# A change to a kernel

A Trainium2 kernel in raw Bass. Each change is traced through the code before it is run; then its result is given, and at the end why.

## The inputs

From the reference program:

~~~python
D_MODEL = 1024
BATCH = 1
SEQ = 512
DEPTH = 2
MIX_WIDTH = D_MODEL
MLA_HEADS = 8
MLA_NOPE_DIM = 64
MLA_ROPE_DIM = 32
MLA_V_DIM = 64
MLA_Q_LORA = 384
MLA_KV_LORA = 256
MLA_WIDTH = MLA_HEADS * MLA_V_DIM
ROPE_THETA = 10000.0
Q_BLOCK = 128
CONV_CH = MIX_WIDTH - MLA_WIDTH
CONV_GROUPS = 8
CONV_K = 31
IN_COLS = MLA_Q_LORA + MLA_KV_LORA + MLA_ROPE_DIM + 2 * CONV_CH
D_FF = 2816
FFN_CONV_K = 3
EPS = 1e-6
DEPTH_2 = 1
HEAD_DIM = 64
N_HEADS = D_MODEL // HEAD_DIM
NSA_HEADS = N_HEADS // 2
SWA_HEADS = N_HEADS - NSA_HEADS
NSA_KV = 2
NSA_GROUP = NSA_HEADS // NSA_KV
SWA_KV = 2
SWA_GROUP = SWA_HEADS // SWA_KV
MIX_WIDTH_2 = (NSA_HEADS + SWA_HEADS) * HEAD_DIM
SWA_WINDOW = 128
NSA_WINDOW = 512
CMP_LEN = 32
CMP_STRIDE = 16
CMP_HIDDEN = 256
SLC_BLOCK = 64
SLC_TOPK = 16
NSA_BRANCHES = 3
BAND_QBLOCK = 128
SLC_QCHUNK = 64
CONV_WIDTH = 3
RMS_EPS = 1e-6
NEG = -1e30
BIG = 1e9
IN_WIDTH = int(sum(IN_SIZES))
IN_SPLITS = [int(v) for v in np.cumsum(IN_SIZES)[:-1]]
def setup_inputs(seed=0):
    out = dict(first_inputs(seed))
    for name, value in second_inputs(seed + 1).items():
        if name != "x":
            out[name + "_2"] = value
    return out
def setup_inputs(seed=0):
    import zlib
    import numpy as np
    out = dict(_drawn_inputs(seed))
    spreads = {}
    factors = {'g_mix': 5.745,
     'g_q': 8.0,
     'g_kv': 8.0,
     'g_conv_ln': 4.236,
     'b_conv_ln': 3.011,
     'g_ffn': 3.615,
     'b_dw_ffn': 2.997,
     'swa_sinks_2': 5.153,
     'conv_b_2': 3.495,
     'b_dw_conv': 3.233}
    for name, (base, spread) in spreads.items():
        noise = np.random.default_rng([zlib.crc32(name.encode()), seed]).standard_normal(out[name].shape)
        drawn = base * np.exp(spread * noise) if base else spread * noise
        out[name] = __import__('jax').numpy.asarray(drawn.astype(out[name].dtype))
    for name, factor in factors.items():
        out[name] = (out[name] * factor).astype(out[name].dtype)
    return out
~~~

## The kernel

This version passes the check below. Parts that the changes do not touch are left out, as marked.

~~~python
import concourse.bass as bass
from concourse import mybir
from contextlib import ExitStack, contextmanager
import numpy as np
P = 128
D, SEQ, DEPTH = 1024, 512, 2
KD = D // P
NT = SEQ // P
EPS = 1e-6
H, NOPE, ROPE, VD = 8, 64, 32, 64
HQ = NOPE + ROPE
QL, KVL = 384, 256
KQ, KKV = QL // P, KVL // P
CCH = D - H * VD
KC = CCH // P
TAPS = 31
PAD = TAPS // 2
SCALE1 = HQ ** -0.5
FF = 2816
KF = FF // P
RAW = 4
SPL = 2
SLAB = 1024
S_IN = 0
S_UQ = S_IN + 2 * KC + KQ + KKV + 1
S_UKV = S_UQ + H
S_O = S_UKV + KVL // P
S_UP = S_O + KD
S_DN = S_UP + 2 * KF
DN_K = (6, 6, 5, 5)
SLABS = S_DN + 4 * KD
GROUPS = SLABS // RAW
assert SLABS % RAW == 0 and sum(DN_K) == KF
Q_CQ = KQ + 1
Q_CKV = Q_CQ + KKV + 1
Q_VAR = Q_CKV + KC + 1
Q_O = Q_VAR + KD + 1
Q_DN = Q_O + KD + 1
IN_ORDER = [("a", 0), ("g", 0), ("a", 1), ("g", 1), ("a", 2), ("g", 2),
            ("c", 0), ("c", 1), ("c", 2), ("c", 3), ("c", 4), ("r", 0), ("a", 3), ("g", 3)]
C_GMIX, C_GFFN, C_GQ, C_GKV, C_BCONV, C_GLN, C_BLN, C_BFFN, C_W0 = 0, 8, 16, 19, 21, 25, 29, 33, 77
C_CONV = 128
C_W1, C_W2 = 256, 300
LCOLS = 384
C2 = LCOLS * DEPTH
H2, HD2, KV2 = 8, 64, 2
CL, CS, CHID = 32, 16, 256
NC = (SEQ - CL) // CS + 1
C2_APRE, C2_APOST, C2_NSA, C2_SWA, C2_FPRE, C2_FPOST, C2_FIN, C2_BFFN = (
    C2, C2 + 8, C2 + 16, C2 + 20, C2 + 24, C2 + 32, C2 + 40, C2 + 48)
C2_W0, C2_W1, C2_W2, C2_PE = C2 + 128, C2 + 172, C2 + 256, C2 + 300
ROPED = [("kc", 0, 512), ("ks", 0, 768), ("kw", 0, 1024), ("kx", 0, 1816)] + \
    [("qn", j, j * P) for j in range(4)] + [("qx", j, 1304 + j * P) for j in range(4)]
T_ORDER = [("vc", 0, 640)] + ROPED + [("gate", 0, 1280)]
V_COLS = (896, 1152, 1944)
NG = 3 * H2
S2_V = len(T_ORDER)
S2_CMP = S2_V + KD // 2
assert S2_CMP - S2_V == RAW
XM = 66
JS = CL // 2
S2_O = S2_CMP + 2 * JS // 4
S2_UP = S2_O + KD
S2_DN = S2_UP + 2 * KF
G2 = DEPTH * GROUPS
SC_CMP, SC_SLC, SC_WIN, SC_SWA = range(4)
STEPS2 = [(b, h, t) for b in (SC_SWA, SC_SLC, SC_WIN) for h in range(H2) for t in range(NT)]
K_EYE, K_SWAP, K_DIAG, K_PREV, K_CMP, K_ROWV, K_INVF, K_TURN, K_SIGN, K_COS, K_SIN = (
    0, 128, 256, 384, 512, 512 + NT * NC, 637, 638, 639, 640, 1152)
KCOLS = 1664
class Tally:
    def __init__(self, sem, before, per):
        self.sem, self.before, self.per = sem, before, per
    def at(self, layer, n):
        return layer * self.per + (n + self.before)
class Link:
    def __init__(self, eng, sem):
        self.eng, self.sem, self.base, self.n, self.total = eng, sem, 0, 0, 0
    def __call__(self, ins):
        self.n += 1
        self.total += 1
        ins.then_inc(self.sem, 1)
        self.eng.wait_ge(self.sem, self.base + self.n)
    @contextmanager
    def loop(self, trips, per):
        outer, before = self.base + self.n, self.total
        with self.eng.Fori(0, trips) as i:
            self.base, self.n = i * per + outer, 0
            yield i
            assert self.total - before == per, (self.total - before, per)
        self.base, self.n, self.total = outer + trips * per, 0, before + trips * per
def build(nc, A, out):
    f32, f32r, bf16, i32 = mybir.dt.float32, mybir.dt.float32r, mybir.dt.bfloat16, mybir.dt.int32
    ALU, ACT, AX = mybir.AluOpType, mybir.ActivationFunctionType, mybir.AxisListType
    ctx = ExitStack()
    with ctx:
        def sb(name, shape, dt=f32):
            return ctx.enter_context(nc.sbuf_tensor(name, shape, dt))
        def sem(name):
            return ctx.enter_context(nc.semaphore(name))
        x = sb("x", [P, KD, SEQ])
        H_HI = -(-nc.sbuf_base // 32) * 32
        h_hi = sb("h_hi", [P, KD, SEQ], f32r)
        h_lo = sb("h_lo", [P, KD, SEQ], f32r)
        raw = sb("raw", [P, RAW, SLAB])
        w_hi = sb("w_hi", [P, SPL, SLAB], f32r)
        w_lo = sb("w_lo", [P, SPL, SLAB], f32r)
        const = sb("const", [P, KCOLS])
        cols = sb("cols", [P, C2 + LCOLS])
# ... lines 110 to 116 left out
        rstd = sb("rstd", [P, 2, SEQ])
        eye_b = sb("eye_b", [P, P], bf16)
        diag_b = sb("diag_b", [P, P], bf16)
        prev_b = sb("prev_b", [P, P], bf16)
        nmax = sb("nmax", [P, 4])
# ... lines 122 to 130 left out
        ARENA = 88 * 1024
        A0 = -(-nc.sbuf_base // 32) * 32
        sb("arena", [P, ARENA // 4 + 8])
        def at(name, shape, off, dt=f32):
            n = int(np.prod(shape[1:])) * 4
            assert off + n <= ARENA, (name, off + n)
            return nc.alloc_sbuf_tensor_at(name, shape, dt, offset=A0 + off)
        KB = 1024
# ... lines 139 to 180 left out
        bank = [ctx.enter_context(nc.psum_tensor(f"bank{i}", [P, SEQ], f32)) for i in range(8)]
        STAT = bank[7]
        C_B = ((bank[4], bank[5]), (bank[3], bank[7]))
        S_B, T_B, O_B, Y_B = (bank[4], bank[5], bank[3]), (bank[6], bank[0]), (bank[1], bank[2]), bank[7]
        raw_ready = [sem(f"raw_ready{i}") for i in range(RAW)]
        def tally(name, before=0, per=0):
            return Tally(sem(name), before, per)
# ... lines 188 to 192 left out
        setup_t = tally("setup_t")
        cols_done = tally("cols_done")
# ... lines 195 to 216 left out
        ST = H * NT
# ... lines 218 to 258 left out
        def kview(ap):
            return ap.rearrange("l (k p) n -> p (l k) n", p=P)
        d_in, d_uq, d_ukv, d_o, d_up, d_dn = (kview(A[n]) for n in ("w_in", "w_uq", "w_ukv", "w_o", "w_up", "w_down"))
        d_in2, d_out2, d_up2, d_dn2 = (kview(A[n]) for n in ("w_in_2", "w_out_2", "w_up_2", "w_down_2"))
        def rows_of(ap):
            return ap.rearrange("(r c) -> r c", c=P)
        ROWS = []
        def put(c, src):
            assert c % P + src.shape[0] <= P
            ROWS.append((rows[c % P:c % P + src.shape[0], c // P, :], src))
# ... lines 269 to 284 left out
        SWAPPED = [S_IN + 11] + [S_UQ + h for h in range(H)]
        def slot(n0, k, n):
            return raw[:, n0 % RAW, 0:k * n].rearrange("p (k n) -> p k n", k=k)
        def parts(n0, k, n):
            return tuple(w[:, n0 % SPL, 0:k * n].rearrange("p (k n) -> p k n", k=k) for w in (w_hi, w_lo))
        def split_aps(g, n0):
            whole = lambda w: w[:, n0 % w.shape[1], :]
            if isinstance(g, int):
                return [(whole, whole)]
            if S_UKV <= n0 < S_O:
                return [(lambda w: whole(w).rearrange("p (z h n) -> p z h n", h=H, z=2),
                         lambda w: whole(w).rearrange("p (h z n) -> p z h n", h=H, z=2))]
            if n0 in SWAPPED:
                k = KD if n0 < S_UQ else KQ
                at_ = lambda a, b: lambda w: w[:, n0 % w.shape[1], 0:k * P].rearrange("p (k n) -> p k n", k=k)[:, :, a:b]
                return [(at_(0, HQ), at_(0, HQ)), (at_(96, 112), at_(80, 96)), (at_(112, 128), at_(64, 80))]
            return [(whole, whole)]
        def keys_of(b, t):
            return (max(0, t - 1), min(2, t + 1)) if b == SC_SWA else (0, t + 1)
# ... lines 304 to 306 left out
            def load(g, n0, dst, src):
                if n0 != S_C0 or isinstance(g, int):
                    sp.wait_ge(lo_ready.sem, g * RAW + (n0 + (n0 == S_C0 - 1 and not isinstance(g, int)) - RAW + 1 + lo_ready.before))
                sp.dma_start(dst, src).then_inc(raw_ready[n0 % RAW], 16)
            def load_up(g, s0, i, src, k0):
                for s in range(4):
                    load(g, s0 + s, slot(s0 + s, KD, P),
                         src[:, bass.ds(k0, KD), bass.ds(i * (2 * P) + (s // 2 * P + s % 2 * FF), P)])
            def load_down(g, s0, i, src, k0):
                for s in range(8):
                    load(g, s0 + s, slot(s0 + s, DN_K[s % 4], P),
                         src[:, bass.ds(k0 + sum(DN_K[:s % 4]), DN_K[s % 4]), bass.ds(i * (2 * P) + s // 4 * P, P)])
# ... lines 319 to 327 left out
                    w = HQ if kind == "r" else P
                    load(g, S_IN + i, slot(S_IN + i, KD, P)[:, :, 0:w], d_in[:, bass.ds(L * KD, KD), c:c + w])
                for h in range(H):
                    load(g, S_UQ + h, slot(S_UQ + h, KQ, P)[:, :, 0:HQ],
                         d_uq[:, bass.ds(L * KQ, KQ), h * HQ:(h + 1) * HQ])
                for k in range(KKV):
                    load(g, S_UKV + k, slot(S_UKV + k, 1, SLAB), d_ukv[:, bass.ds(L * KKV + k, 1), :])
                for m in range(KD):
                    load(g, S_O + m, slot(S_O + m, KD, P), d_o[:, bass.ds(L * KD, KD), m * P:(m + 1) * P])
                with sp.Fori(0, KF // 2) as i:
                    load_up(g + i, S_UP, i, d_up, L * KD)
                with sp.Fori(0, KD // 2) as i:
                    load_down(g + i * 2, S_DN, i, d_dn, L * KF)
            for i, (_, _, c) in enumerate(T_ORDER):
                load(G2, i, slot(i, KD, P), d_in2[:, :, c:c + P])
            for q in range(KD // 2):
                for i, c in enumerate(V_COLS):
                    load(G2, S2_V + q, slot(S2_V + q, 2, 3 * P)[:, :, i * P:(i + 1) * P], d_in2[:, 2 * q:2 * q + 2, c:c + P])
            sp.wait_ge(x_done.sem, x_done.at(DEPTH, 0))
            for dst, t in ((w2k[:, :, 0:HD2], 0), (w2k[:, :, HD2:], 0), (w2v[:, :, :], 1)):
                sp.dma_start(dst, A["cmp_w2_2"][0, t].rearrange("(m p) n -> p m n", p=P)).then_inc(w2_ready, 16)
            for t in range(2):
                for q in range(JS // 4):
                    load(G2, S2_CMP + t * (JS // 4) + q, slot(S2_CMP + t * (JS // 4) + q, 4, CHID),
                         A["cmp_w1_2"][0, t].rearrange("(j p) n -> p j n", p=P)[:, 4 * q:4 * q + 4, :])
            for m in range(KD):
                load(G2, S2_O + m, slot(S2_O + m, KD, P), d_out2[:, :, m * P:(m + 1) * P])
            with sp.Fori(0, KF // 2) as i:
                load_up(i + G2, S2_UP, i, d_up2, 0)
            with sp.Fori(0, KD // 2) as i:
                load_down(i * 2 + G2, S2_DN, i, d_dn2, 0)
            sp.wait_ge(out_c.sem, 2 * NT)
            sp.dma_start(out[0].rearrange("(t p) d -> p t d", p=P), x_out[:, :, :]).then_inc(stored, 16)
            sp.wait_ge(stored, 16)
        @block.tensor
        def _(pe):
            mm = nc.tensor.matmul
            def mm3(o, w, m, start, stop):
                (wh, wl), (mh, ml) = w, m
                mm(o, wh, mh, start=start, stop=False)
                mm(o, wh, ml, start=False, stop=False)
                return mm(o, wl, mh, start=False, stop=stop)
            def slab_ready(g, n0):
                pe.wait_ge(lo_ready.sem, g * RAW + (n0 + 1 + lo_ready.before))
            def sums(L, src, n_ready, n_free):
                pe.wait_ge(ssq_done.sem, ssq_done.at(L, n_ready))
                if n_free is not None:
                    pe.wait_ge(rstd_done.sem, rstd_done.at(L, n_free))
                mm(STAT[:, :], ones[:, :], src, start=True, stop=True).then_inc(stat_done.sem, 1)
            pe.wait_ge(loaded[0], 16)
            pe.wait_ge(rows_ready, 16 * len(ROWS))
            for gq in range(9):
                last = nc.tensor.transpose(bank[4 + gq // 3][:, (gq % 3) * P:(gq % 3 + 1) * P], rows[:, gq, :], eye)
                if gq % 3 == 2:
                    last.then_inc(setup_t.sem, 1)
            pe.wait_ge(loaded[1], 16)
            for c in range(KD):
                if c >= 4:
                    pe.wait_ge(x_done.sem, c - 3)
                for t in range(NT):
                    last = nc.tensor.transpose(bank[c % 4][:, t * P:(t + 1) * P], x_in[:, t, c * P:(c + 1) * P], eye)
                last.then_inc(setup_t.sem, 1)
            pe.wait_ge(fixed.sem, 1)
            def up(g, L, i, s0, k0):
                for s in range(4):
                    slab_ready(g, s0 + s)
                    pe.wait_ge(z_done.sem, z_done.at(L, i * 4 + (s - 3)))
                    w = parts(s0 + s, KD, P)
                    for k in range(KD):
                        if k0 is not None:
                            pe.wait_ge(op_lo.sem, op_lo.at(L, k0 + k + 1))
                        last = mm3(bank[s][:, :], (w[0][:, k, :], w[1][:, k, :]), (h_hi[:, k, :], h_lo[:, k, :]),
                                   k == 0, k == KD - 1)
                    last.then_inc(slab_used.sem, 1)
            def down(g, L, i, s0, xn):
                for s in range(8):
                    m = s // 4
                    slab_ready(g, s0 + s)
                    if s % 4 == 0:
                        pe.wait_ge(x_done.sem, x_done.at(L, i * 2 + (xn + m - 1)))
                    kk = sum(DN_K[:s % 4])
                    pe.wait_ge(al_done.sem, al_done.at(L, kk + DN_K[s % 4]))
                    w = parts(s0 + s, DN_K[s % 4], P)
                    for k in range(DN_K[s % 4]):
                        last = mm3(bank[4 + m][:, :], (w[0][:, k, :], w[1][:, k, :]),
                                   (a_hi[:, kk + k, :], a_lo[:, kk + k, :]), kk + k == 0, kk + k == KF - 1)
                    last.then_inc(slab_used.sem, 1)
            with pe.Fori(0, DEPTH) as L:
                g = L * GROUPS
                sums(L, ssq[:, :], 0, None)
                for i, (kind, j) in enumerate(IN_ORDER):
                    slab_ready(g, S_IN + i)
                    if i >= 7:
                        was, wj = IN_ORDER[i - 7]
                        if was in "ag":
                            pe.wait_ge(u_done.sem, u_done.at(L, wj + 1))
                        else:
                            pe.wait_ge(c_copy.sem, c_copy.at(L, wj + 1))
                    w = parts(S_IN + i, KD, P)
                    for k in range(KD):
                        if i == 0:
                            pe.wait_ge(op_lo.sem, op_lo.at(L, k + 1))
                        last = mm3(bank[i % 7][:, :], (w[0][:, k, :], w[1][:, k, :]), (h_hi[:, k, :], h_lo[:, k, :]),
                                   k == 0, k == KD - 1)
                    last.then_inc(slab_used.sem, 1)
                    if i == 12:
                        sums(L, ssq[:, :], Q_CQ, 1)
                sums(L, ssq[:, :], Q_CKV, 2)
                pe.wait_ge(c_copy.sem, c_copy.at(L, KQ + KKV))
                for h in range(H):
                    slab_ready(g, S_UQ + h)
                    if h >= 4:
                        pe.wait_ge(qn_done.sem, qn_done.at(L, h - 3))
                        pe.wait_ge(qr_done.sem, qr_done.at(L, h - 3))
                    w = parts(S_UQ + h, KQ, P)
                    for k in range(KQ):
                        if h == 0:
                            pe.wait_ge(op_lo.sem, op_lo.at(L, KD + k + 1))
                        last = mm3(bank[h % 4][:, :], (w[0][:, k, :], w[1][:, k, :]), (c_hi[:, k, :], c_lo[:, k, :]),
                                   k == 0, k == KQ - 1)
                    last.then_inc(slab_used.sem, 1)
                pe.wait_ge(kr_done.sem, kr_done.at(L, 1))
                pe.wait_ge(u_done.sem, u_done.at(L, KC))
                pe.wait_ge(op_lo.sem, op_lo.at(L, KD + KQ + KKV))
                slab_ready(g, S_UKV + KKV - 1)
                w = [(w_hi[:, (S_UKV + k) % SPL, :], w_lo[:, (S_UKV + k) % SPL, :]) for k in range(KKV)]
                for i in range(H // 2):
                    if i >= 2:
                        pe.wait_ge(k_done.sem, k_done.at(L, 2 * (i - 1)))
                    for k in range(KKV):
                        last = mm3(bank[4 + i % 2][:, :], [z[:, i * P:(i + 1) * P] for z in w[k]],
                                   (c_hi[:, KQ + k, :], c_lo[:, KQ + k, :]), k == 0, k == KKV - 1)
                    last.then_inc(kp_done.sem, 1)
                pe.wait_ge(qn_done.sem, qn_done.at(L, H))
                pe.wait_ge(qr_done.sem, qr_done.at(L, H))
                for t in range(NT):
                    tok = slice(t * P, (t + 1) * P)
                    for k in range(KKV):
                        last = mm3(bank[t][:, :], (c_hi[:, KQ + k, tok], c_lo[:, KQ + k, tok]),
                                   [z[:, H * NOPE:] for z in w[k]], k == 0, k == KKV - 1)
# ... lines 468 to 471 left out
                def scores(s):
                    h, t = divmod(s, NT)
                    if s >= 3:
                        pe.wait_ge(e_done.sem, e_done.at(L, s - 2))
                    mm(S_B[s % 3][:, :], qT[0:HQ, h, t * P:(t + 1) * P], kT[0:HQ, h, :],
                       start=True, stop=True).then_inc(s_done.sem, 1)
                def turn(s):
                    pe.wait_ge(e_done.sem, e_done.at(L, s + 1))
                    if s >= 2:
                        pe.wait_ge(pt_done.sem, pt_done.at(L, s - 1))
                    for k in range(NT):
                        last = nc.tensor.transpose(T_B[s % 2][:, k * P:(k + 1) * P], pr[:, s % 3, k * P:(k + 1) * P], eye)
                    last.then_inc(t_done.sem, 1)
                def values(s):
                    h = s // NT
                    pe.wait_ge(pt_done.sem, pt_done.at(L, s + 1))
                    if s >= 2:
                        pe.wait_ge(y_done.sem, y_done.at(L, s - 1))
                    for k in range(NT):
                        last = mm(O_B[s % 2][:, 0:VD], pt[:, s % 2, k * P:(k + 1) * P], vN[:, k, h * VD:(h + 1) * VD],
                                  start=k == 0, stop=k == NT - 1)
                    last.then_inc(o_done.sem, 1)
                def y_chunk(c):
                    pe.wait_ge(y_done.sem, y_done.at(L, 2 * NT * (c + 1)))
                    if c >= 1:
                        pe.wait_ge(y_lo.sem, y_lo.at(L, c))
                    for t in range(NT):
                        last = nc.tensor.transpose(Y_B[:, t * P:(t + 1) * P], y[:, t, c * P:(c + 1) * P], eye)
                    last.then_inc(yt_done.sem, 1)
                for s in range(ST + 5):
                    if s < ST:
                        scores(s)
                    if 2 <= s < ST + 2:
                        turn(s - 2)
                    if 3 <= s < ST + 3:
                        values(s - 3)
                    if s >= 2 * NT + 4 and (s - 4) % (2 * NT) == 0:
                        y_chunk((s - 4) // (2 * NT) - 1)
                pe.wait_ge(tap_done.sem, tap_done.at(L, (KC - 1) * TAPS))
                pe.wait_ge(ptap_done.sem, ptap_done.at(L, TAPS + 1))
                pe.wait_ge(rstd_done.sem, rstd_done.at(L, 3))
                pe.wait_ge(y_lo.sem, y_lo.at(L, KC))
                for c in range(KC):
                    last = mm(STAT[:, :], ones[:, :], cacc[:, c, :], start=c == 0, stop=c == KC - 1)
                last.then_inc(stat_done.sem, 1)
                pe.wait_ge(cen_done.sem, cen_done.at(L, KC))
                sums(L, ssq[:, :], Q_VAR, None)
                for m in range(KD):
                    slab_ready(g, S_O + m)
                    if m >= 2:
                        pe.wait_ge(x_done.sem, x_done.at(L, m - 1))
                    w = parts(S_O + m, KD, P)
                    for k in range(KD):
                        if m == 0:
                            if k < KC:
                                pe.wait_ge(y_lo.sem, y_lo.at(L, k + 1))
                            else:
                                pe.wait_ge(u_lo.sem, u_lo.at(L, k - KC + 1))
                        last = mm3(bank[m % 2][:, :], (w[0][:, k, :], w[1][:, k, :]), (h_hi[:, k, :], h_lo[:, k, :]),
                                   k == 0, k == KD - 1)
                    last.then_inc(slab_used.sem, 1)
                sums(L, ssq[:, :], Q_O, 4)
                with pe.Fori(0, KF // 2) as i:
                    up(g + i, L, i, S_UP, KD + KQ + KKV)
                with pe.Fori(0, KD // 2) as i:
                    down(g + i * 2, L, i, S_DN, KD)
            N = DEPTH
            sums(N, ssq[:, :], 0, None)
            sums(N, ssq[:, :], KD + 1, 1)
            def swap_halves(r):
                pe.wait_ge(rc_done.sem, r + 2)
                if r >= 2:
                    pe.wait_ge(rope_done.sem, r - 1)
                mm(bank[4 + r % 2][:, :], const[:, K_SWAP:K_SWAP + P], tz[:, r % 2, :], start=True, stop=True)\
                    .then_inc(sw_done.sem, 1)
            for i in range(len(T_ORDER)):
                slab_ready(G2, i)
                if i >= 4:
                    pe.wait_ge(rc_done.sem, i - 3)
                w = parts(i, KD, P)
                for k in range(KD):
                    if i == 0:
                        pe.wait_ge(op_lo.sem, op_lo.at(N, k + 1))
                    last = mm3(bank[i % 4][:, :], (w[0][:, k, :], w[1][:, k, :]), (h_hi[:, k, :], h_lo[:, k, :]),
                               k == 0, k == KD - 1)
                last.then_inc(slab_used.sem, 1)
                if i >= 2:
                    swap_halves(i - 2)
            pe.wait_ge(rc_done.sem, len(T_ORDER))
            for t in range(NT):
                last = nc.tensor.transpose(bank[6][:, t * NG:(t + 1) * NG], tz[0:NG, 0, t * P:(t + 1) * P], eye[0:NG, 0:NG])
            last.then_inc(gate_mm.sem, 1)
            for q in range(KD // 2):
                slab_ready(G2, S2_V + q)
                w = parts(S2_V + q, 2, 3 * P)
                for t in range(NT):
                    tok = slice(t * P, (t + 1) * P)
                    for k in range(2):
                        kk = 2 * q + k
                        last = mm3(bank[t][:, 0:3 * P], (h_hi[:, kk, tok], h_lo[:, kk, tok]),
                                   (w[0][:, k, :], w[1][:, k, :]), kk == 0, kk == KD - 1)
                last.then_inc(slab_used.sem, 1)
            pe.wait_ge(v2_done.sem, NT)
            for t in range(2):
                pe.wait_ge(xe_l.sem, t + 1)
                for q in range(JS // 4):
                    n0 = S2_CMP + t * (JS // 4) + q
                    slab_ready(G2, n0)
                    w = parts(n0, 4, CHID)
                    for jj in range(4):
                        j = 4 * q + jj
                        last = mm3(bank[t][0:XM, 0:CHID], [z[:, t, j * 64:j * 64 + XM] for z in (xe_hi, xe_lo)],
                                   (w[0][:, jj, :], w[1][:, jj, :]), j == 0, j == JS - 1)
                    last.then_inc(slab_used.sem, 1)
            for t in range(2):
                pe.wait_ge(hn_done.sem, t + 1)
                for m in range(2):
                    last = nc.tensor.transpose(bank[4 + t][:, m * 64:m * 64 + 2 * NC], hn[0:2 * NC, t, m * P:(m + 1) * P],
                                               eye[0:2 * NC, 0:2 * NC])
                last.then_inc(ht_mm.sem, 1)
            pe.wait_ge(w2_ready, 48)
            pe.wait_ge(rope_done.sem, len(ROPED))
            pe.wait_ge(hid_done.sem, 1)
            for m in range(2):
                last = mm(bank[2][:, 0:2 * NC], w2k[:, m, :], hid[:, m, :], start=m == 0, stop=m == 1)
            last.then_inc(kv_mm.sem, 1)
            pe.wait_ge(hid_done.sem, 2)
            for v in range(KV2):
                for m in range(2):
                    last = mm(bank[3][0:NC, v * HD2:(v + 1) * HD2], hid[:, 2 + m, v * NC:(v + 1) * NC], w2v[:, m, :],
                              start=m == 0, stop=m == 1)
            last.then_inc(kv_mm.sem, 1)
            def half(h):
                return slice(h % 2 * HD2, (h % 2 + 1) * HD2)
            def cmp_scores(t):
                pe.wait_ge(kv_done.sem, 2)
                if t >= 2:
                    pe.wait_ge(cs_sub.sem, t - 1)
                for h in range(H2):
                    v = h // (H2 // KV2)
                    last = mm(C_B[t % 2][h % 2][:, h // 2 * NC:(h // 2 + 1) * NC], qn[half(h), h // 2, t * P:(t + 1) * P],
                              kcT[half(h), v * NC:(v + 1) * NC], start=True, stop=True)
                last.then_inc(cs_mm.sem, 1)
            def cmp_values(t):
                pe.wait_ge(cs_exp.sem, t + 1)
                if t == 0:
                    pe.wait_ge(gate_done.sem, 1)
                else:
                    pe.wait_ge(ct_done.sem, 2 * t)
                for h in range(H2):
                    last = nc.tensor.transpose(T_B[h // 4][0:NC, h % 4 * P:(h % 4 + 1) * P],
                                               cs[:, t % 2, h * NC:(h + 1) * NC], eye)
                    if h % 4 == 3:
                        last.then_inc(ct_mm.sem, 1)
                pe.wait_ge(ct_done.sem, 2 * (t + 1))
                if t >= 2:
                    pe.wait_ge(yc_done.sem, t - 1)
                for h in range(H2):
                    v = h // (H2 // KV2)
                    last = mm(O_B[t % 2][:, h * HD2:(h + 1) * HD2], ct[0:NC, h, :], vcn[0:NC, v * HD2:(v + 1) * HD2],
                              start=True, stop=True)
                last.then_inc(co_mm.sem, 1)
            for t in range(NT + 1):
                if t < NT:
                    cmp_scores(t)
                if t >= 1:
                    cmp_values(t - 1)
            pe.wait_ge(sinks_ready, 16)
            pe.wait_ge(yc_done.sem, NT)
            def scores2(s):
                b, h, t = STEPS2[s]
                q, k = {SC_SLC: (qn, "ks"), SC_WIN: (qn, "kw"), SC_SWA: (qx, "kx")}[b]
                k0, n = keys_of(b, t)
                if s >= 3:
                    pe.wait_ge(e_done.sem, e_done.at(N, s - 2))
                o = S_B[s % 3]
                mm(o[:, 0:n * P], q[half(h), h // 2, t * P:(t + 1) * P],
                   k2[k][half(h), h // (H2 // KV2), k0 * P:(k0 + n) * P], start=True, stop=False)
                if n == 2 and b == SC_SWA:
                    mm(o[:, 0:P], eye_b[:, :], prev_b[:, :], start=False, stop=False)
                last = mm(o[:, (n - 1) * P:n * P], eye_b[:, :], diag_b[:, :], start=False, stop=True)
                if b == SC_SWA:
                    last = mm(o[:, n * P:n * P + 1], ones[0:1, :], sinks[0:1, h:h + 1], start=True, stop=True)
                last.then_inc(s_done.sem, 1)
            def turn2(s):
                b, h, t = STEPS2[s]
                pe.wait_ge(e_done.sem, e_done.at(N, s + 1))
                if s >= 2:
                    pe.wait_ge(pt_done.sem, pt_done.at(N, s - 1))
                for k in range(keys_of(b, t)[1]):
                    last = nc.tensor.transpose(T_B[s % 2][:, k * P:(k + 1) * P], pr2[:, s % 3, k * P:(k + 1) * P], eye)
                last.then_inc(t_done.sem, 1)
            def values2(s):
                b, h, t = STEPS2[s]
                k0, n = keys_of(b, t)
                c = {SC_SLC: 0, SC_WIN: 1, SC_SWA: 2}[b] * P + h // (H2 // KV2) * HD2
                pe.wait_ge(pt_done.sem, pt_done.at(N, s + 1))
                if s >= 2:
                    pe.wait_ge(y_done.sem, y_done.at(N, s - 1))
                for k in range(n):
                    last = mm(O_B[s % 2][:, 0:HD2], pt2[:, s % 2, k * P:(k + 1) * P], v2[:, k0 + k, c:c + HD2],
                              start=k == 0, stop=k == n - 1)
                last.then_inc(o_done.sem, 1)
            for s in range(len(STEPS2) + 3):
                if s < len(STEPS2):
                    scores2(s)
                if 2 <= s < len(STEPS2) + 2:
                    turn2(s - 2)
                if s >= 3:
                    values2(s - 3)
            for c in range(KD):
                src = yn if c < KC else yw
                pe.wait_ge(ys_done.sem, NT if c < KC else 2 * NT)
                if c >= 2:
                    pe.wait_ge(y_lo.sem, y_lo.at(N, c - 1))
                for t in range(NT):
                    last = nc.tensor.transpose(bank[2 + c % 2][:, t * P:(t + 1) * P],
                                               src[:, t, c % KC * P:(c % KC + 1) * P], eye)
                last.then_inc(yt_done.sem, 1)
            for m in range(KD):
                slab_ready(G2, S2_O + m)
                if m >= 2:
                    pe.wait_ge(mix_done.sem, m - 1)
                w = parts(S2_O + m, KD, P)
                for k in range(KD):
                    if m == 0:
                        pe.wait_ge(y_lo.sem, y_lo.at(N, k + 1))
                    last = mm3(bank[m % 2][:, :], (w[0][:, k, :], w[1][:, k, :]), (h_hi[:, k, :], h_lo[:, k, :]),
                               k == 0, k == KD - 1)
                last.then_inc(slab_used.sem, 1)
            sums(N, ssq[:, :], 2 * (KD + 1), 2)
            sums(N, ssq[:, :], 3 * (KD + 1), 3)
            with pe.Fori(0, KF // 2) as i:
                up(i + G2, N, i, S2_UP, KD)
            with pe.Fori(0, KD // 2) as i:
                down(i * 2 + G2, N, i, S2_DN, 2 * KD)
            sums(N, ssq[:, :], 4 * (KD + 1), 4)
            for t in range(NT):
                for c in range(KD):
                    if t == 0:
                        pe.wait_ge(x_done.sem, x_done.at(DEPTH, 3 * KD + c + 1))
                    if c % 4 == 0 and t >= 1:
                        pe.wait_ge(out_c.sem, 2 * (t - 1) + c // 4 + 1)
                    last = nc.tensor.transpose(bank[c // 4][:, (c % 4) * P:(c % 4 + 1) * P],
                                               x[:, c, t * P:(t + 1) * P], eye)
                    if c % 4 == 3:
                        last.then_inc(out_t.sem, 1)
        @block.scalar
        def _(act):
            A_ = nc.scalar.activation
            link = Link(act, act_link)
            act.wait_ge(fixed_p.sem, 1)
            for dst, src in ROWS:
                act.dma_start(dst, src).then_inc(rows_ready, 16)
            def split(L, g, n0):
                more = 2 if isinstance(L, int) and L == DEPTH and n0 >= S2_V else 0
                act.wait_ge(raw_ready[n0 % RAW], (g + (n0 // RAW + 1 + more)) * 16)
                if n0 >= SPL:
                    act.wait_ge(slab_used.sem, g * RAW + (n0 - SPL + 1))
                for dst, src in split_aps(g, n0):
                    last = A_(dst(w_hi), src(raw), ACT.Copy)
                last.then_inc(hi_ready.sem, 1)
            def inv_root(L, n_stat, n, width):
                act.wait_ge(stat_done.sem, stat_done.at(L, n_stat))
                link(A_(rstd[:, n % 2, :], STAT[:, :], ACT.Ln, bias=epsc[:, :], scale=1.0 / width))
                A_(rstd[:, n % 2, :], rstd[:, n % 2, :], ACT.Exp, scale=-0.5).then_inc(rstd_done.sem, 1)
            def op_high(L, n, dst, c):
                act.wait_ge(op_f.sem, op_f.at(L, n + 1))
                A_(dst, tz[:, c % 4, :], ACT.Copy).then_inc(op_hi.sem, 1)
            for b in range(3):
                act.wait_ge(setup_t.sem, b + 1)
                A_(cols[:, b * 384:(b + 1) * 384], bank[4 + b][:, 0:384], ACT.Copy).then_inc(cols_done.sem, 1)
            act.wait_ge(trig_arg.sem, 1)
            A_(trig[:, :], ang[:, :], ACT.Sin).then_inc(trig_sin.sem, 1)
            act.wait_ge(cols_done.sem, 3)
            act.wait_ge(fixed.sem, 1)
            for n0 in range(SPL):
                split(0, 0, n0)
            def up(g, L, i, s0, c_w1, c_b, fn):
                for j in range(2):
                    for s in (2 * j, 2 * j + 1):
                        split(L, g, s0 + s + SPL)
                        act.wait_ge(slab_used.sem, g * RAW + (s0 + s + 1))
                        if s == 2 * j:
                            act.wait_ge(al_done.sem, al_done.at(L, i * 2 + (j - 1)))
                        ch = i * 2 + (j + (s % 2) * KF)
                        A_(tz[:, s, :], bank[s][:, :], ACT.Identity, bias=c_b(ch), scale=c_w1(ch)).then_inc(z1_done.sem, 1)
                    act.wait_ge(z_done.sem, z_done.at(L, i * 4 + (2 * j + 1)))
                    A_(tz[:, 2 * j, :], tz[:, 2 * j, :], fn).then_inc(g_done.sem, 1)
                    act.wait_ge(af_done.sem, af_done.at(L, i * 2 + (j + 1)))
                    A_(a_hi[:, bass.ds(i * 2 + j, 1), :], tz[:, 2 * j + 1:2 * j + 2, :], ACT.Copy).then_inc(ah_done.sem, 1)
# ... lines 763 to 832 left out
            N = DEPTH
# ... lines 834 to 838 left out
            def step2(n0):
                split(N, G2, n0 + SPL)
                act.wait_ge(slab_used.sem, G2 * RAW + n0 + 1)
# ... lines 842 to 936 left out
        def _(dve):
            v = nc.vector
            link = Link(dve, dve_link)
            def col(c):
                return lc[:, c:c + 1]
            def split(g, n0):
                dve.wait_ge(hi_ready.sem, g * RAW + (n0 + 1))
                for dst, src in split_aps(g, n0):
                    last = v.tensor_tensor(dst(w_lo), src(raw), dst(w_hi).bitcast(f32), ALU.subtract)
                last.then_inc(lo_ready.sem, 1)
# ... lines 947 to 967 left out
            dve.wait_ge(loaded[0], 16)
            v.tensor_copy(diag_b[:, :], const[:, K_DIAG:K_DIAG + P])
            v.tensor_copy(prev_b[:, :], const[:, K_PREV:K_PREV + P])
            v.tensor_copy(eye_b[:, :], eye).then_inc(fixed.sem, 1)
            for c in range(KD):
                dve.wait_ge(setup_t.sem, 3 + c + 1)
# ... lines 974 to 994 left out
            def up(g, L, i, s0, shifts, tap):
                for j in range(2):
                    for s in (2 * j, 2 * j + 1):
                        split(g, s0 + s + SPL)
                        dve.wait_ge(z1_done.sem, z1_done.at(L, i * 4 + (s + 1)))
                        ch = i * 2 + (j + (s % 2) * KF)
                        for n, sh in enumerate(shifts):
                            a, b = max(0, -sh), SEQ - max(0, sh)
                            ins = v.scalar_tensor_tensor(tz[:, s, a:b], bank[s][:, a + sh:b + sh], tap(n, ch), tz[:, s, a:b],
                                                         ALU.mult, ALU.add)
                            if n == 0:
                                link(ins)
                            else:
                                ins.then_inc(z_done.sem, 1)
                    dve.wait_ge(g_done.sem, g_done.at(L, i * 2 + (j + 1)))
                    dve.wait_ge(z_done.sem, z_done.at(L, i * 4 + (2 * j + 2)))
                    v.tensor_tensor(tz[:, 2 * j + 1, :], tz[:, 2 * j, :], tz[:, 2 * j + 1, :], ALU.mult).then_inc(af_done.sem, 1)
                    dve.wait_ge(ah_done.sem, ah_done.at(L, i * 2 + (j + 1)))
                    v.tensor_tensor(a_lo[:, bass.ds(i * 2 + j, 1), :], tz[:, 2 * j + 1:2 * j + 2, :],
                                    a_hi[:, bass.ds(i * 2 + j, 1), :].bitcast(f32), ALU.subtract).then_inc(al_done.sem, 1)
            def down2(g, i, splits):
                for s in range(8):
                    if s < splits:
                        split(g, S2_DN + s + SPL)
                    if s % 4 == 3:
                        dve.wait_ge(slab_used.sem, g * RAW + (S2_DN + s + 1))
                        dst = mixf[:, bass.ds(i * 2 + s // 4, 1), :].rearrange("p a n -> p (a n)")
                        v.tensor_copy(dst, bank[4 + s // 4][:, :]).then_inc(x_done.sem, 1)
            with link.loop(DEPTH, 2 + H + 2 * KF) as L:
# ... lines 1024 to 1029 left out
                taps = [0]
                def conv(n, upto=(KC - 1) * TAPS):
                    for idx in range(taps[0], min(taps[0] + n, upto)):
                        k, c = (idx // 2, idx % 2) if idx < 2 * TAPS else (idx - 2 * TAPS, 2)
                        wc = col(C_CONV + k * KC + c)
                        src = u_pad[:, c, k:k + SEQ]
                        if c == 2 and k:
                            dve.wait_ge(tap_done.sem, tap_done.at(L, idx))
                        elif k:
                            dve.wait_ge(tap_done.sem, tap_done.at(L, idx - 1))
                        if k == 0:
                            ins = v.tensor_scalar(cacc[:, c, :], src, wc, col(C_BCONV + c), ALU.mult, ALU.add)
                        else:
                            ins = v.scalar_tensor_tensor(cacc[:, c, :], src, wc, cacc[:, c, :], ALU.mult, ALU.add)
                        ins.then_inc(tap_done.sem, 1)
                    taps[0] = min(taps[0] + n, max(upto, taps[0]))
                for i, (kind, j) in enumerate(IN_ORDER):
# ... lines 1047 to 1054 left out
                        dve.wait_ge(slab_used.sem, g * RAW + (S_IN + i + 1))
                        b = bank[i % 7]
                        dve.wait_ge(u_done.sem, u_done.at(L, 3))
                        v.tensor_tensor(tz[64:96, 2, :], b[64:96, :], trig[64:96, :], ALU.mult)
                        link(v.tensor_tensor(tz[64:96, 3, :], b[96:128, :], trig[96:128, :], ALU.mult))
                        link(v.tensor_tensor(kT[64:96, 0, :], tz[64:96, 2, :], tz[64:96, 3, :], ALU.add))
                        v.tensor_copy(kT[64:96, 1:H, :], kT[64:96, 0:1, :].to_broadcast([32, H - 1, SEQ])).then_inc(kr_done.sem, 1)
                    if i >= 4:
                        conv(3, 2 * TAPS)
                dve.wait_ge(u_done.sem, u_done.at(L, KC))
                dve.wait_ge(kr_done.sem, kr_done.at(L, 1))
                dve.wait_ge(rstd_done.sem, rstd_done.at(L, 3))
                op_gen(L, KD, KQ + KKV, craw, lambda c: col(C_GQ + c), lambda c: 1 if c < KQ else 0, c_hi, c_lo)
                dve.wait_ge(op_lo.sem, op_lo.at(L, KD + KQ + KKV))
                for h in range(H):
                    split(g, S_UQ + h + SPL)
                    dve.wait_ge(slab_used.sem, g * RAW + (S_UQ + h + 1))
                    b = bank[h % 4]
                    v.scalar_tensor_tensor(tz[64:96, 2, :], b[64:96, :], SCALE1, trig[64:96, :], ALU.mult, ALU.mult)
                    link(v.scalar_tensor_tensor(tz[64:96, 3, :], b[96:128, :], SCALE1, trig[96:128, :], ALU.mult, ALU.mult))
                    v.tensor_tensor(qT[64:96, h, :], tz[64:96, 2, :], tz[64:96, 3, :], ALU.add).then_inc(qr_done.sem, 1)
                    dve.wait_ge(qr_done.sem, qr_done.at(L, h + 1))
                    conv(1)
                conv(8)
                for k in range(KKV):
                    split(g, S_UKV + k + SPL)
                for s in range(ST + 6):
                    if s < ST:
                        dve.wait_ge(s_done.sem, s_done.at(L, s + 1))
                        if s >= 4:
                            dve.wait_ge(e_done.sem, e_done.at(L, s - 3))
                        v.tensor_reduce(nmax[:, s % 4:s % 4 + 1], S_B[s % 3][:, :], AX.X, ALU.max, negate=True).then_inc(nm_done.sem, 1)
                    if 1 <= s <= ST:
                        q = s - 1
                        dve.wait_ge(e_done.sem, e_done.at(L, q + 1))
                        if q >= 4:
                            dve.wait_ge(y_done.sem, y_done.at(L, q - 3))
                        v.reciprocal(rinv[:, q % 4:q % 4 + 1], rsum[:, q % 4:q % 4 + 1]).then_inc(r_done.sem, 1)
                    if 4 <= s < ST + 4:
                        q = s - 4
                        h, t = divmod(q, NT)
                        dve.wait_ge(o_done.sem, o_done.at(L, q + 1))
                        dve.wait_ge(r_done.sem, r_done.at(L, q + 1))
                        v.tensor_scalar(y[:, t, h * VD:(h + 1) * VD], O_B[q % 2][:, 0:VD], rinv[:, q % 4:q % 4 + 1], None,
                                        ALU.mult).then_inc(y_done.sem, 1)
                    if s >= 2 * NT + 5 and (s - 5) % (2 * NT) == 0:
                        c = (s - 5) // (2 * NT) - 1
                        dve.wait_ge(y_hi.sem, y_hi.at(L, c + 1))
                        v.tensor_tensor(h_lo[:, c, :], Y_B[:, :], h_hi[:, c, :].bitcast(f32), ALU.subtract).then_inc(y_lo.sem, 1)
                    conv(3)
                conv((KC - 1) * TAPS)
                dve.wait_ge(ptap_done.sem, ptap_done.at(L, TAPS + 1))
                dve.wait_ge(tap_done.sem, tap_done.at(L, (KC - 1) * TAPS))
                dve.wait_ge(stat_done.sem, stat_done.at(L, 4))
                for c in range(KC):
                    v.scalar_tensor_tensor(cacc[:, c, :], STAT[:, :], -1.0 / CCH, cacc[:, c, :], ALU.mult, ALU.add).then_inc(cen_done.sem, 1)
                dve.wait_ge(cen_done.sem, cen_done.at(L, KC))
                dve.wait_ge(rstd_done.sem, rstd_done.at(L, 4))
                for c in range(KC):
                    v.scalar_tensor_tensor(cacc[:, c, :], cacc[:, c, :], col(C_GLN + c), rstd[:, 1, :],
                                           ALU.mult, ALU.mult).then_inc(ln_done.sem, 1)
                for c in range(KC):
                    dve.wait_ge(u_hi.sem, u_hi.at(L, c + 1))
                    v.tensor_tensor(h_lo[:, KC + c, :], tz[:, c, :], h_hi[:, KC + c, :].bitcast(f32), ALU.subtract).then_inc(u_lo.sem, 1)
                for m in range(KD):
                    split(g, S_O + m + SPL)
                    dve.wait_ge(slab_used.sem, g * RAW + (S_O + m + 1))
                    v.tensor_tensor(x[:, m, :], bank[m % 2][:, :], x[:, m, :], ALU.add).then_inc(x_done.sem, 1)
                dve.wait_ge(x_done.sem, x_done.at(L, KD))
                dve.wait_ge(rstd_done.sem, rstd_done.at(L, 5))
                op_gen(L, KD + KQ + KKV, KD, x, lambda c: col(C_GFFN + c), lambda c: 0, h_hi, h_lo)
                with link.loop(KF // 2, 4) as i:
                    up(g + i, L, i, S_UP, (-1, 1), lambda n, ch: lc[:, bass.ds(ch + (C_W0, C_W2)[n], 1)])
                with dve.Fori(0, KD // 2) as i:
                    for s in range(8):
                        split(g + i * 2, S_DN + s + SPL)
                        if s % 4 == 3:
                            m = s // 4
                            dve.wait_ge(slab_used.sem, g * RAW + (i * 8 + (S_DN + s + 1)))
                            v.tensor_tensor(x[:, bass.ds(i * 2 + m, 1), :].rearrange("p a n -> p (a n)"), bank[4 + m][:, :],
                                            x[:, bass.ds(i * 2 + m, 1), :].rearrange("p a n -> p (a n)"), ALU.add).then_inc(x_done.sem, 1)
            N = DEPTH
            dve.wait_ge(x_done.sem, x_done.at(N, 0))
            dve.wait_ge(rstd_done.sem, rstd_done.at(N, 1))
            for c in range(KD):
                v.scalar_tensor_tensor(x[:, c, :], x[:, c, :], cols[:, C2_FIN + c:C2_FIN + c + 1], rstd[:, 0, :],
                                       ALU.mult, ALU.mult).then_inc(x_done.sem, 1)
            dve.wait_ge(x_done.sem, x_done.at(N, KD))
            dve.wait_ge(rstd_done.sem, rstd_done.at(N, 2))
            op_gen(N, 0, KD, x, lambda c: cols[:, C2_APRE + c:C2_APRE + c + 1], lambda c: 0, h_hi, h_lo)
            def blocks(t):
                link(v.memset(xe[:, t, :], 0.0))
                xj = xe[:, t, 0:JS * 64].rearrange("p (j n) -> p j n", j=JS)
                src = (kc_rot, vc_raw)[t][:, :].rearrange("p (c j a) -> p a j c", j=CS // 2, a=2)
                for a in range(2):
                    for hd in range(KV2):
                        for e in range(2):
                            v.tensor_copy(xj[a * 64:(a + 1) * 64, e * (CS // 2):(e + 1) * (CS // 2), hd * NC:(hd + 1) * NC],
                                          src[hd * 64:(hd + 1) * 64, a, :, e:e + NC])
# ... lines 1154 to 1157 left out
            def blocks_low(t):
                dve.wait_ge(xe_h.sem, t + 1)
                v.tensor_tensor(xe_lo[:, t, :], xe[:, t, :], xe_hi[:, t, :].bitcast(f32), ALU.subtract)\
                    .then_inc(xe_l.sem, 1)
# ... lines 1162 to 1223 left out
            for s in range(len(STEPS2) + 4):
                if s < len(STEPS2):
# ... lines 1226 to 1228 left out
                    if s >= 4:
                        dve.wait_ge(e_done.sem, e_done.at(N, s - 3))
                    v.tensor_reduce(nmax[:, s % 4:s % 4 + 1], S_B[s % 3][:, 0:n], AX.X, ALU.max, negate=True).then_inc(nm_done.sem, 1)
                if 1 <= s <= len(STEPS2):
                    q = s - 1
# ... lines 1234 to 1265 left out
            def add_normed(src, gcol, nx):
                for c in range(KD + 1):
                    if c < KD:
                        v.scalar_tensor_tensor(tz[:, c % 2, :], src[:, c, :], cols[:, gcol + c:gcol + c + 1], rstd[:, 0, :],
                                               ALU.mult, ALU.mult).then_inc(op2.sem, 1)
                        op2.before += 1
                    if c >= 1:
                        dve.wait_ge(op2.sem, op2.before - (c < KD))
                        v.tensor_tensor(x[:, c - 1, :], x[:, c - 1, :], tz[:, (c - 1) % 2, :], ALU.add).then_inc(x_done.sem, 1)
                        dve.wait_ge(x_done.sem, x_done.at(N, nx + c))
# ... lines 1276 to 1287 left out
        def _(pool):
# ... lines 1289 to 1291 left out
            def zero(L, stat):
                if stat is not None:
                    pool.wait_ge(stat_done.sem, stat_done.at(L, stat))
                one = ones[:, 0:1].to_broadcast([P, SEQ])
                p.tensor_tensor(ssq[:, :], one, one, ALU.subtract).then_inc(ssq_done.sem, 1)
            def square(chunk, n):
                pool.wait_ge(ssq_done.sem, n)
                link(p.tensor_tensor(sq[:, :], chunk, chunk, ALU.mult))
                p.tensor_tensor(ssq[:, :], ssq[:, :], sq[:, :], ALU.add).then_inc(ssq_done.sem, 1)
            def squares(L, n0, count, chunk, ready, stat):
                zero(L, stat)
                for c in range(count):
                    ready(c)
                    square(chunk(c), ssq_done.at(L, n0 + c))
            def squares_down(L, src, stat, n0, nx):
                zero(L, stat)
                with link.loop(KD // 2, 2) as i:
                    for m in range(2):
                        pool.wait_ge(x_done.sem, x_done.at(L, i * 2 + (nx + m + 1)))
                        square(src[:, bass.ds(i * 2 + m, 1), :].rearrange("p a n -> p (a n)"),
                               ssq_done.at(L, i * 2 + (n0 + m)))
            pool.wait_ge(fixed.sem, 1)
            squares(0, -KD, KD, lambda c: x[:, c, :], lambda c: pool.wait_ge(x_done.sem, c + 1), None)
            def conv_last(L):
                c = KC - 1
                wide = lambda j: lc[:, j:j + 1].to_broadcast([P, SEQ])
                pool.wait_ge(u_done.sem, u_done.at(L, KC))
                p.tensor_tensor(cacc[:, c, :], u_pad[:, c, 0:SEQ], wide(C_CONV + c), ALU.mult).then_inc(ptap_done.sem, 1)
                pool.wait_ge(ptap_done.sem, ptap_done.at(L, 1))
                p.tensor_tensor(cacc[:, c, :], cacc[:, c, :], wide(C_BCONV + c), ALU.add).then_inc(ptap_done.sem, 1)
                for k in range(1, TAPS):
                    pool.wait_ge(ptap_done.sem, ptap_done.at(L, k + 1))
                    link(p.tensor_tensor(sq[:, :], u_pad[:, c, k:k + SEQ], wide(C_CONV + k * KC + c), ALU.mult))
                    p.tensor_tensor(cacc[:, c, :], cacc[:, c, :], sq[:, :], ALU.add).then_inc(ptap_done.sem, 1)
# ... lines 1326 to 1335 left out
            N = DEPTH
# ... lines 1337 to 1340 left out
_INS = ["x", "positions", "g_mix", "w_in", "g_q", "w_uq", "g_kv", "w_ukv", "w_dw_conv", "b_dw_conv", "g_conv_ln",
# ... lines 1342 to 1345 left out
def constants():
# ... lines 1347 to 1358 left out
    k[64:128, K_INVF] = np.tile(inv, 4)
# ... lines 1360 to 1364 left out
    a = np.arange(SEQ, dtype=np.float32)[None, :] * np.tile(inv, P // half)[:, None]
# ... lines 1366 to 1368 left out
def kernel(**inputs):
    import concourse.bacc as bacc
    from concourse.bass_utils import run_bass_kernel_spmd
    nc = bacc.Bacc("TRN2", target_bir_lowering=False, num_devices=1)
    arrays = {n: np.ascontiguousarray(inputs[n]) for n in _INS}
    arrays["consts"] = constants()
    aps = {n: nc.dram_tensor(f"in_{n}", a.shape, mybir.dt.from_np(a.dtype), kind="ExternalInput").ap()
           for n, a in arrays.items()}
    out = nc.dram_tensor("out", (1, SEQ, D), mybir.dt.float32, kind="ExternalOutput").ap()
    build(nc, aps, out)
    r = run_bass_kernel_spmd(nc, [{f"in_{n}": a for n, a in arrays.items()}], core_ids=[0])
    return r.results[0]["out"]
~~~

## The check

Each version is built for the chip and then run in the instruction-level simulator with its race detector on. The run must end, and the outputs must be finite and agree with the reference within bounds. A version can fail by a data race, a semaphore race, a deadlock, NaN or inf, wrong values, a read of memory that it has not written, or a refusal by the build. The simulator fills memory that was never written with NaN and refuses most reads of bytes that still belong to an earlier tile.

## Change 1, to the kernel above

~~~diff
--- before.py
+++ after.py
@@ -57,6 +57,7 @@
 S2_V = len(T_ORDER)
 S2_CMP = S2_V + KD // 2
 assert S2_CMP - S2_V == RAW
+WAKE = 26
 XM = 66
 JS = CL // 2
 S2_O = S2_CMP + 2 * JS // 4
@@ -374,6 +375,9 @@
                 if n_free is not None:
                     pe.wait_ge(rstd_done.sem, rstd_done.at(L, n_free))
                 mm(STAT[:, :], ones[:, :], src, start=True, stop=True).then_inc(stat_done.sem, 1)
+            def wake(n):
+                for _ in range(n):
+                    mm(bank[6][:, 0:P], eye_b[:, :], diag_b[:, :], start=True, stop=True)
             pe.wait_ge(loaded[0], 16)
             pe.wait_ge(rows_ready, 16 * len(ROWS))
             for gq in range(9):
@@ -415,6 +419,7 @@
             with pe.Fori(0, DEPTH) as L:
                 g = L * GROUPS
                 sums(L, ssq[:, :], 0, None)
+                wake(WAKE)
                 for i, (kind, j) in enumerate(IN_ORDER):
                     slab_ready(g, S_IN + i)
                     if i >= 7:
@@ -531,6 +536,7 @@
                                    k == 0, k == KD - 1)
                     last.then_inc(slab_used.sem, 1)
                 sums(L, ssq[:, :], Q_O, 4)
+                wake(WAKE)
                 with pe.Fori(0, KF // 2) as i:
                     up(g + i, L, i, S_UP, KD + KQ + KKV)
                 with pe.Fori(0, KD // 2) as i:
@@ -538,6 +544,7 @@
             N = DEPTH
             sums(N, ssq[:, :], 0, None)
             sums(N, ssq[:, :], KD + 1, 1)
+            wake(WAKE)
             def swap_halves(r):
                 pe.wait_ge(rc_done.sem, r + 2)
                 if r >= 2:
@@ -637,6 +644,7 @@
                 if t >= 1:
                     cmp_values(t - 1)
             pe.wait_ge(sinks_ready, 16)
+            wake(36)
             pe.wait_ge(yc_done.sem, NT)
             def scores2(s):
                 b, h, t = STEPS2[s]
@@ -701,6 +709,7 @@
                 last.then_inc(slab_used.sem, 1)
             sums(N, ssq[:, :], 2 * (KD + 1), 2)
             sums(N, ssq[:, :], 3 * (KD + 1), 3)
+            wake(WAKE)
             with pe.Fori(0, KF // 2) as i:
                 up(i + G2, N, i, S2_UP, KD)
             with pe.Fori(0, KD // 2) as i:
~~~

### Trace

1. The hunks in order.
   - `WAKE = 26` is a module constant.
   - `wake(n)` issues n matmuls `eye_b` × `diag_b` into `bank[6][:, 0:P]`, with `start=True, stop=True` and no wait or increment.
   - Call 1 is in the layer loop, after `sums(L, ssq[:, :], 0, None)`.
   - Call 2 is after the `Q_O` sums.
   - Call 3 is after the two `N` sums.
   - Call 4, `wake(36)`, is after `sinks_ready` and before `yc_done`.
   - Call 5 is after the last sums before the final `up`.

2. Operands. `eye_b` and `diag_b` are [128,128] bf16 in SBUF; the output is 128 fp32 columns, 512 bytes of one 2 KiB bank. `scores2` already multiplies this pair in this form. DVE writes `diag_b`, `prev_b`, then `eye_b` with `.then_inc(fixed.sem, 1)`, and PE executes `pe.wait_ge(fixed.sem, 1)` before the loop. The Trainium skill's TensorE page calls DVE strict FIFO, and the increment sits on the last copy. The operands are written before the first wake.

3. Counts. No wake matmul increments anything, so `slab_used`, `stat_done` and the rest keep their values. `WAKE` clashes with no printed name. No deadlock arises here.

4. Does a wake damage a PE accumulation in bank 6? In the input projection, i = 6 and i = 13 use `bank[6]`, each starting at k = 0 with `start=True`. No group in bank 6 is open at any call: up uses banks 0-3, down 4-5, sums bank 7. The Trainium skill's TensorE page says matmuls start and complete in program order, so later bank 6 groups overwrite the wake data.

5. Call 1, L = 0: who last used bank 6? In setup, gq = 6, 7, 8 transpose into `bank[4 + gq // 3]`, which is bank 6, columns 0:384. gq = 8 raises `setup_t` to 3. ACT then runs, for b = 2, `act.wait_ge(setup_t.sem, 3)` and `A_(cols[:, 768:1152], bank[6][:, 0:384], ACT.Copy).then_inc(cols_done.sem, 1)`. Is that read finished before PE writes `bank[6][:, 0:128]`?

6. PE waits between those two points: `loaded[1]`; `x_done` at 1 to 4 for c = 4..7; `fixed.sem`; and in `sums`, `ssq_done.at(0, 0)`, with `n_free` None so no `rstd_done` wait. `ssq_done` comes from POOL: `zero(0, None)`, then eight squares, each behind `x_done` c + 1. The setup loop for `x_done` begins with DVE's `dve.wait_ge(setup_t.sem, 3 + c + 1)`, raised by PE itself; the loop's remaining body is left out. `fixed` is raised by DVE after `loaded[0]`. None of these printed links passes through ACT's copy or `cols_done`.

7. Does the unchanged kernel order that pair elsewhere? Yes: its first later write to bank 6 is at i = 6, behind `slab_ready(g, S_IN + 0)`. That waits `lo_ready`, which follows `hi_ready`, which follows ACT's `split(0, 0, 0)`; ACT issues that only after `act.wait_ge(cols_done.sem, 3)`. Call 1 stands before the first `slab_ready`, so it loses that chain. The ACT read and PE write overlap in columns 0:128 of one bank with no printed order. The Trainium skill's PSUM page says to guard PSUM by bank × quadrant, since a PE write against an ACT read there collides. If ACT were late, `cols` 768:896 would also receive the diagonal mask.

8. Call 1 at L = 1, and call 2. The last readers of bank 6 are attention's `pt` copies, `T_B[0]`. Every `values(s)` waits `pt_done.at(L, s + 1)` up to s = 31; the even last step 30 is covered at 31. These are closed before `y_chunk` and the output projection. For i = 13, `u_done.at(L, KC)` was waited before attention.

9. Call 3. Layer 1's attention closed bank 6 in the same way, and the gate transposes into bank 6 come later on PE, so this call is clean.

10. Call 4. Compressed attention transposes h = 0..3 into bank 6. At t = 3 `cmp_values` waits `ct_done` 2·(3 + 1) = 8 before its value matmuls, so both banks' reads are over; the gate read was closed at t = 0 by `gate_done`. `yc_done` guards `O_B`, banks 1 and 2, so placing the wake ahead of it is harmless.

11. Call 5. `values2` waits `pt_done` through the last of the 96 steps, and the mix stage uses banks 0-3. Clean.

12. Four placements close and the first does not. In layer 0 PE may overwrite `bank[6][:, 0:P]` while ACT's third `cols` copy is pending, because `sums` proves only that x was squared. Timing usually puts the copy much earlier, so values would likely survive, but a race detector works on ordering. The remaining doubt is the left-out part of DVE's setup loop, which could hold a `cols_done` wait; no printed line suggests one. The forecast is a data race on bank 6.

Verdict before the run: it fails with a data race (chance of passing: 20 in 100).

### Result

The version failed with a data race.

~~~text
PsumBankConflict: PSUM bank conflict (core 0): PE WRITE(bank6) and the earlier Activation READ(bank6) both use PSUM bank 6, partitions 0-31, and nothing orders them: the earlier instruction is Activation instruction #36 and engine PE is only synchronized with Activation instructions through #0.
Prior Instruction I-5368 : ACT Activation wait:S[setup_t]>=3 out=[dt.float32@cols_set+768:[[1152, 128], [1, 384]]] in=[dt.float32@bank6_set:[[512, 128], [1, 384]], 0, 1, 0] func=ActivationFunctionType.Copy  update:S[cols_done]++1
Current Instruction I-795 :  PE Matmult out=[dt.float32@bank6_set:[[512, 128], [1, 128]]] in=[dt.bfloat16@diag_b_set:[[128, 128], [1, 128]], dt.bfloat16@eye_b_set:[[128, 128], [1, 128]]] start_tensor_calc=True stop_tensor_calc=True tile_size=(128, 128) tile_position=(0, 0) 
~~~

## Trying a fix

Steps 5 to 7 found this. I-5368 is ACT's copy of `bank[6]` columns 0:384 behind `setup_t` 3; I-795 is a 128-column matmul of `wake`. PE's synchronization reaches only Activation #0, not #36. PE needs `cols_done` at 3 before the layer loop.

~~~diff
--- before.py
+++ after.py
@@ -393,4 +393,5 @@
                 last.then_inc(setup_t.sem, 1)
             pe.wait_ge(fixed.sem, 1)
+            pe.wait_ge(cols_done.sem, 3)
             def up(g, L, i, s0, k0):
                 for s in range(4):
~~~

The third `cols` copy raises `cols_done` to 3, so every setup read of banks 4 to 6 precedes the first wake. ACT reaches those copies through `fixed_p` and `setup_t`; PE has issued all its setup increments by then, so no cycle appears. No count changes. The other four calls have closed readers by steps 8 to 11. The remaining risk is a reader of bank 6 in left-out lines. Chance of passing: 91 in 100.

The patched version passed the check.

The run confirms that PE's one wait for `cols_done` at 3 orders the pair, and the checker found no other fault. The patched version was not run on a chip. It cures the fault and keeps all five calls. PE gives up overlapping the first `sums` with ACT's last setup copy. The order needs the wait only before the first `wake`; it need not stand before the layer loop, as the try says. The forecast that the other four calls are closed leans, through steps 8 to 11, on left-out increments; the pass agrees with it.

## Why change 1 failed

The rule is that a PE write and an ACT read in one bank and quadrant need an order. The message states it, and on the chip the hardware neither arbitrates nor stalls.

Before the change, the first `slab_ready` gave that order through `lo_ready`, `hi_ready` and ACT's wait for its three copies. A chip would raise `PSUM_COLLISION` and could corrupt `cols` if the two overlapped; whether timing brings that is not run.

The trace in hindsight. The forecast was right. Steps 5 to 7 decided it, and the patched version's pass bears them out: one wait for ACT's copies was enough.

Step 8 is false in "closed before `y_chunk` and the output projection": `y_chunk(0)` runs at s = 12, and further chunks at 20 and 28, while `values(30)` runs at s = 33. Only the last chunk, at s = 36, follows it; the output projection does too, so the closure for calls 1 and 2 stands.

Step 12 left open a `cols_done` wait in DVE's left-out setup lines; the message's "only synchronized with Activation instructions through #0" settles that. Steps 8 to 11 lean on left-out increments such as those of `ct_done`, `gate_done` and `pt_done`. The failing run does not test them; the patched version keeps those calls and passes, which agrees with them.

To carry over. When filler matmuls are added to a PE stream, find, for each place and each trip of its loop, the last access by another engine to the PSUM bank and quadrants they write, and check that a wait before the first filler orders it after that access; a chain begun by a later wait does not count.
